# A change to a kernel

A Trainium2 kernel in Tile for eight cores. Each change is traced through the code before it is run; then its result is given, and at the end why.

## The inputs

From the reference program:

~~~python
D_MODEL = 2048
BATCH = 1
SEQ = 256
DEPTH = 1
HEAD_DIM = 64
NSA_HEADS = 16
NSA_KV_HEADS = 2
NSA_HPG = NSA_HEADS // NSA_KV_HEADS
CMP_LEN = 32
CMP_STRIDE = 16
CMP_HIDDEN = 128
SLC_BLOCK = 64
N_SELECT = 16
NSA_WINDOW = 512
FORCE_BONUS = 1e4
SWA_HEADS = 16
SWA_KV_HEADS = 2
SWA_HPG = SWA_HEADS // SWA_KV_HEADS
SWA_WINDOW = 128
REL_BUCKETS = 32
REL_EXACT = 16
REL_MAX_DIST = 2048
PEER_HEADS = 8
PEER_NKEYS = 128
PEER_EXPERTS = PEER_NKEYS * PEER_NKEYS
PEER_QDIM = 256
PEER_TOPK = 16
PEER_CHUNK = 128
Q_BLOCK = 128
NEG = -1e30
RMS_EPS = 1e-6
NSA_Q_W = NSA_HEADS * HEAD_DIM
NSA_KV_W = NSA_KV_HEADS * HEAD_DIM
NSA_GATE_W = NSA_HEADS * 3
SWA_Q_W = SWA_HEADS * HEAD_DIM
SWA_KV_W = SWA_KV_HEADS * HEAD_DIM
MIX_WIDTH = NSA_Q_W + SWA_Q_W
PROJ_SPLITS = (NSA_Q_W, NSA_KV_W, NSA_KV_W, NSA_KV_W, NSA_KV_W, NSA_KV_W, NSA_KV_W, NSA_GATE_W, SWA_Q_W, SWA_KV_W, SWA_KV_W)
PROJ_WIDTH = sum(PROJ_SPLITS)
SLC_OFFSETS = (-1, 0, 1, 2, 3)
_drawn_inputs = setup_float32
def setup_float32(seed: int = 0) -> dict:
    key = jax.random.key(0)
    ks = jax.random.split(key, 18)
    def nrm(k, shape, s):
        return jax.random.normal(k, shape, jnp.float32) * s
    return {
        'x': nrm(ks[0], (BATCH, SEQ, D_MODEL), 1.0),
        'attn_norm': 1.0 + nrm(ks[1], (DEPTH, D_MODEL), 0.02),
        'w_in': nrm(ks[2], (DEPTH, D_MODEL, PROJ_WIDTH), D_MODEL ** -0.5),
        'cmp_pos_k': nrm(ks[3], (DEPTH, CMP_LEN, HEAD_DIM), 0.1),
        'cmp_w1_k': nrm(ks[4], (DEPTH, CMP_LEN * HEAD_DIM, CMP_HIDDEN), (CMP_LEN * HEAD_DIM) ** -0.5),
        'cmp_w2_k': nrm(ks[5], (DEPTH, CMP_HIDDEN, HEAD_DIM), CMP_HIDDEN ** -0.5),
        'cmp_pos_v': nrm(ks[6], (DEPTH, CMP_LEN, HEAD_DIM), 0.1),
        'cmp_w1_v': nrm(ks[7], (DEPTH, CMP_LEN * HEAD_DIM, CMP_HIDDEN), (CMP_LEN * HEAD_DIM) ** -0.5),
        'cmp_w2_v': nrm(ks[8], (DEPTH, CMP_HIDDEN, HEAD_DIM), CMP_HIDDEN ** -0.5),
        'sinks': nrm(ks[9], (DEPTH, SWA_HEADS), 0.5),
        'w_out': nrm(ks[10], (DEPTH, MIX_WIDTH, D_MODEL), MIX_WIDTH ** -0.5),
        'ffn_norm': 1.0 + nrm(ks[11], (DEPTH, D_MODEL), 0.02),
        'peer_wq': nrm(ks[12], (DEPTH, D_MODEL, PEER_HEADS * PEER_QDIM), D_MODEL ** -0.5),
        'peer_subkeys': nrm(ks[13], (DEPTH, 2, PEER_NKEYS, PEER_QDIM // 2), (PEER_QDIM // 2) ** -0.5),
        'peer_u': nrm(ks[14], (DEPTH, PEER_EXPERTS, D_MODEL), D_MODEL ** -0.5),
        'peer_v': nrm(ks[15], (DEPTH, PEER_EXPERTS, D_MODEL), (PEER_HEADS * PEER_TOPK) ** -0.5),
        'rel_bias': nrm(ks[16], (REL_BUCKETS, NSA_HEADS + SWA_HEADS), 0.5),
        'final_norm': 1.0 + nrm(ks[17], (D_MODEL,), 0.02),
    }
def setup_float32(seed=0):
    import zlib
    import numpy as np
    out = dict(_drawn_inputs(seed))
    spreads = {}
    factors = {'attn_norm': 7.101,
     'cmp_pos_k': 8.0,
     'sinks': 21.704,
     'ffn_norm': 41.139,
     'final_norm': 8.0,
     'cmp_pos_v': 8.0}
    for name, (base, spread) in spreads.items():
        noise = np.random.default_rng([zlib.crc32(name.encode()), seed]).standard_normal(out[name].shape)
        drawn = base * np.exp(spread * noise) if base else spread * noise
        out[name] = jnp.asarray(drawn.astype(out[name].dtype))
    for name, factor in factors.items():
        out[name] = (out[name] * factor).astype(out[name].dtype)
    return out
def setup_inputs():
    return {k: jnp.asarray(v).astype(jnp.bfloat16) for k, v in setup_float32(0).items()}
~~~

## The kernel

This version passes the check below. Parts that the changes do not touch are left out, as marked.

~~~python
import math
from contextlib import ExitStack
import ml_dtypes
import numpy as np
import concourse.bass as bass
from concourse import mybir
BF = mybir.dt.bfloat16
F32 = mybir.dt.float32
U16 = mybir.dt.uint16
ACT = mybir.ActivationFunctionType
ALU = mybir.AluOpType
AX = mybir.AxisListType
# ... lines 13 to 42 left out
def kernel(tc, ins, outs):
    nc = tc.nc
    out = outs[0]
    pid = nc.partition_id()
    grp = pid // 4
    sub = pid % 4
# ... lines 49 to 55 left out
    c_bk = nc.inline_tensor(bk.astype(ml_dtypes.bfloat16), name="c_bk")
# ... lines 57 to 62 left out
    def allgather(dst, src):
        with tc.collective(replica_groups=RG, shared_outs=[dst], sems=1) as cc:
            inc = cc.remote_dma_broadcast_einops(dst, src, remote_sem=cc.sems[0], repeat="R p f -> S p R f")
            cc.wait_inc(cc.sems[0], inc, acquire=[dst])
    def alltoall(dst, src, pattern):
        with tc.collective(replica_groups=RG, shared_outs=[dst], sems=1) as cc:
            inc = cc.remote_dma_broadcast_einops(dst, src, remote_sem=cc.sems[0], rearrange=pattern)
            cc.wait_inc(cc.sems[0], inc, acquire=[dst])
    V, S, T, G, SP = nc.vector, nc.scalar, nc.tensor, nc.gpsimd, nc.sync
    with ExitStack() as top:
        top.enter_context(tc.manual_schedule())
        const = top.enter_context(tc.sbuf_pool(name="const", bufs=1))
        big = top.enter_context(tc.sbuf_pool(name="big", bufs=20))
        psG = top.enter_context(tc.psum_pool(name="psG", bufs=6))
# ... lines 77 to 84 stand in the diff
        def uload(n=1, held=False):
            for _ in range(n):
                e = ustate["load"]
                if e >= 16:
                    return
                ustate["load"] += 1
                un = big.tile([128, 2048], BF, name="un", tag="uv")
# ... lines 92 to 97 stand in the diff
                h = ustate["half"]
                if h >= 32:
                    return
                ustate["half"] += 1
                e, hb = divmod(h, 2)
                if hb == 0:
                    UT.append(big.tile([128, 16, 128], BF, name="ut", tag="uv"))
                un = un_tiles[e]
                pt = psU.tile([128, 8, 128], BF, name="ptu", tag="psU")
                for k in range(8):
                    T.transpose(pt[:, k, :], un[:, 128 * (8 * hb + k) : 128 * (8 * hb + k) + 128], idb)
                dst = UT[e][:, 8 * hb : 8 * hb + 8, :]
                if engs[i % len(engs)] == "v":
                    V.tensor_copy(dst, pt[:])
                else:
                    S.copy(dst, pt[:])
        cbt = const.tile([128, 400], BF, name="cbt")
        cft = const.tile([128, 130], F32, name="cft")
        idb = cbt[:, 0:128]
# ... lines 117 to 119 left out
        idf = cft[:, 0:128]
# ... lines 121 to 126 left out
        gfin = const.tile([128, 256], BF, name="gfin")
        skT = const.tile([128, 2, 128], F32, name="skT")
        wqp = const.tile([128, 16, 256], BF, name="wqp")
        HSt = [const.tile([128, 256 + 2 * t], F32, name=f"HS{t}") for t in range(2)]
        XG = [const.tile([128, 8, 256 + 2 * t], F32, name=f"XG{t}", tag=f"xg{t}") for t in range(2)]
        def rstd_cols(ssq, n, name):
            t = const.tile([128, n], F32, name=name + "_ms")
            V.tensor_scalar(t[:], ssq, 1.0 / 2048.0, EPS, ALU.mult, ALU.add)
            r = const.tile([128, n], F32, name=name)
            G.tensor_tensor(r[:], t[:], mhalf[:, 0:n], ALU.pow)
            return r
        with ExitStack() as mx:
            mp = mx.enter_context(tc.sbuf_pool(name="mp", bufs=1))
            wk = mx.enter_context(tc.sbuf_pool(name="wk", bufs=3))
            G.memset(mhalf[:], -0.5)
            G.memset(ones_f[:], 1.0)
            rb = mp.tile([33, 4], BF, name="rb")
            G.memset(rb[32:33, :], 1.0)
            KCs = mp.tile([64, 80], F32, name="KCs")
            G.memset(KCs[:], 0.0)
            xr = mp.tile([128, 2, 2048], BF, name="xr", tag="m8c")
            xv = ins["x"][0].rearrange("(a p) d -> p a d", p=128)
            bkt = mp.tile([33, 1024], BF, name="bkt", tag="bk")
# ... lines 150 to 158 stand in the diff
                sl = slice(512 * c, 512 * c + 512)
                SP.dma_start(out=xr[:, :, sl], in_=xv[:, :, sl])
            W = ins["w_in"][0].rearrange("(k p) c -> p k c", p=128)
            wkv = mp.tile([128, 16, 256], BF, name="wkv", tag="mka")
            wq = mp.tile([128, 16, 262], BF, name="wq")
            kcol = 960 + 256 * sub + 64 * grp + (sub // 3) * (2864 - 1792)
            for half in range(2):
                ks = slice(8 * half, 8 * half + 8)
                SP.dma_start(out=wkv[:, ks, :], in_=W[:, ks, bass.ds(kcol, 256)])
            SP.dma_start(out=cft[:], in_=c_f[:, :])
            gat32 = mp.tile([128, 16], F32, name="gat32")
            gp = psU.tile([128, 16], BF, name="gp", tag="psU")
            T.transpose(gp[:], gatn[:], idb[0:16, 0:16])
            V.tensor_copy(gat32[:], gp[:])
# ... lines 173 to 175 left out
            TBr = mp.tile([128, 4, 384], BF, name="TBr", tag="tp")
            def bias_rows():
                for kind in range(2):
                    fp = psU.tile([2, 512], F32, name="fp", tag="psU")
# ... lines 180 to 246 stand in the diff
            for a in range(2):
                T.transpose(kvp[a][:], Pk[:, a, :], idf)
            vn = Pkv[:, :, 1].rearrange("p a w q -> p a q w")
            for a in range(2):
                S.copy(KSb[:, a, 0], vn[:, a])
                V.tensor_sub(KSb[:, a, 1], vn[:, a], KSb[:, a, 0])
            V.tensor_copy(KS[0:64, 0:128], kvp[0][0:64, :])
# ... lines 254 to 282 stand in the diff
                    pt = pg([128, 128], BF, name="pt3")
                    T.transpose(pt[:], skn[:, i], idb)
                    S.copy(skT[:, i, :], pt[:])
                pt = pg([128, 2], BF, name="pt5")
                T.transpose(pt[:], gfb[:], idb[0:2, 0:2])
                V.tensor_copy(gff[:], pt[:])
                for t in range(2):
                    pt = pg([128, 256], BF, name="pt4")
                    for a in range(2):
# ... lines 292 to 339 stand in the diff
            Vt = mp.tile([128, 3, 2, 2, 64], BF, name="Vt")
            G.tensor_copy(Vt[:].rearrange("p b a h d -> p b (a h d)"), KA[:].bitcast(BF)[:, bass.ds(grp * 4 + 1, 3), 256:512])
            sg = mp.tile([128, 2, 2, 3], F32, name="sg")
            o_sb = mp.tile([128, 2, 4, 64], F32, name="o_sb")
            oS = [mp.tile([128, 2, 256], BF, name=f"oS{ab}") for ab in range(2)]
            oA = [mp.tile([128, 8, 2, 256], BF, name=f"oA{ab}", tag=("m8a", "m8b")[ab]) for ab in range(2)]
            sma = mp.tile([128, 4, 3], F32, name="sma")
            mna = mp.tile([128, 4, 3], F32, name="mna")
            cfa = mp.tile([128, 4, 3], F32, name="cfa")
            units = [(1, h, a) for h in range(2) for a in range(2)] + [(0, h, a) for h in range(2) for a in range(2)]
            st = [dict() for _ in units]
            def logits(u):
                kind, h, a = units[u]
                n = 128 * (a + 1)
                j0 = 128 * (1 - a)
                d = st[u]
                q = qT[:, 2 * kind + h, 128 * a : 128 * a + 128]
                ps = pg([128, 2, 256], name="lg")
                if kind:
                    T.matmul(ps[:, 0, 0:n], q, kT[:, 2, 0:n], start=True, stop=True)
                else:
                    T.matmul(ps[:, :, 0:n], q, kT[:, 0:2, 0:n], start=True, stop=True)
                p = wk.tile([128, 2, 256], BF, name="p")
                d["p"] = p
                bias = TB[:, 2 * kind + h, j0 : j0 + n]
                if kind:
                    mn = wk.tile([128, 1], F32, name="mnb")
                    sm = wk.tile([128, 2], F32, name="smb")
                    d["sm"] = sm
                    V.tensor_tensor_reduce(ps[:, 0, 0:n], ps[:, 0, 0:n], bias, -1.0, nsnk[:, h : h + 1], ALU.add, ALU.min, mn[:])
                    S.activation(p[:, 0, 0:n], ps[:, 0, 0:n], ACT.Exp, bias=mn[:], scale=-1.0, accum_out=sm[:, 0:1])
                    S.activation(sm[:, 1:2], nsnk[:, h : h + 1], ACT.Exp, bias=mn[:], scale=-1.0)
                else:
                    for br in range(2):
                        mn = mna[:, u - 4, 1 + br : 2 + br]
                        V.tensor_tensor_reduce(ps[:, br, 0:n], ps[:, br, 0:n], bias, -1.0, BIG, ALU.add, ALU.min, mn)
                    for br in range(2):
                        mn = mna[:, u - 4, 1 + br : 2 + br]
                        S.activation(p[:, br, 0:n], ps[:, br, 0:n], ACT.Exp, bias=mn, scale=-1.0, accum_out=sma[:, u - 4, 1 + br : 2 + br])
            def ptrans(u):
                kind, h, a = units[u]
                d = st[u]
                pt = pg([128, 2, 2, 128], BF, name="pta")
                pT = wk.tile([128, 2, 2, 128], BF, name="pTa")
                d["pT"] = pT
                nb = 1 if kind else 2
                for br in range(nb):
                    for s in range(a + 1):
                        T.transpose(pt[:, br, s, :], d["p"][:, br, 128 * s : 128 * s + 128], idb)
                cp = S.copy if (kind or a == 0) else V.tensor_copy
                cp(pT[:, 0:nb, 0 : a + 1, :], pt[:, 0:nb, 0 : a + 1, :])
            def pvm(u):
                kind, h, a = units[u]
                d = st[u]
                nb = 1 if kind else 2
                pv = pg([128, 2, 64], name="pv")
                for br in range(nb):
                    for s in range(a + 1):
                        for hl in range(2):
                            T.matmul(pv[:, br, :], d["pT"][:, br, s, :], Vt[:, 2 if kind else br, s, hl, :], start=(s == 0 and hl == 0), stop=(s == a and hl == 1))
                o = o_sb[:, a, 2 * kind + h, :]
                if kind:
                    rs = wk.tile([128, 1], F32, name="rsb")
                    V.tensor_add(rs[:], d["sm"][:, 0:1], d["sm"][:, 1:2])
                    V.reciprocal(rs[:], rs[:])
                    V.tensor_scalar(o, pv[:, 0, :], rs[:], None, ALU.mult)
                else:
# ... lines 407 to 413 stand in the diff
                for a in range(2):
                    T.transpose(po[:, 128 * a : 128 * a + 128], o_sb[:, a, 2 * ab : 2 * ab + 2, :].rearrange("p h d -> p (h d)"), idf)
                S.copy(oS[ab][:, 0, :], po[:])
                V.tensor_sub(oS[ab][:, 1, :], po[:], oS[ab][:, 0, :])
                allgather(oA[ab][:].rearrange("p r h f -> p r (h f)"), oS[ab][:].rearrange("p h f -> p (h f)"))
# ... lines 419 to 423 left out
            def compress1():
                hp = pg([128, 2, 2, 16], name="hp")
                for i in range(2):
                    for j in range(8):
                        for w in range(2):
                            T.matmul(hp[:, i], w1[:, i, j, w, :], X2[:, i, j, w], start=(j == 0 and w == 0), stop=(j == 7 and w == 1))
# ... lines 430 to 435 left out
                V.tensor_tensor(z[:], z[:], zc[:, :, 0, 15:16].to_broadcast([128, 2, 15]), ALU.add)
                V.tensor_mul(z2[:], z[:], z[:])
                V.tensor_scalar(z2[:], z2[:], 0.044715, 1.0, ALU.mult, ALU.add)
                V.tensor_mul(z2[:], z2[:], z[:])
                S.activation(z2[:], z2[:], ACT.Tanh, scale=math.sqrt(2.0 / math.pi))
                V.scalar_tensor_tensor(hh[:], z2[:], 1.0, z[:], ALU.add, ALU.mult)
                V.tensor_scalar(w2f[:, 0, :].rearrange("p (w q) -> p w q", w=2), w2[:, 0, :].rearrange("p (q w) -> p w q", w=2), 0.5, None, ALU.mult)
                V.tensor_scalar(w2f[:, 1, :], w2[:, 1, :], 0.5, None, ALU.mult)
                return hh
            def compress2(hh):
                cp = pg([64, 128], name="cp")
                T.matmul(cp[:, 0:15], w2f[:, 0, :], hh[:, 0, :], start=True, stop=True)
                T.matmul(cp[0:15, 64:128], hh[:, 1, :], w2f[:, 1, :], start=True, stop=True)
# ... lines 449 to 454 left out
            c0 = cfa[:, :, 0]
            def cmp_logits():
                V.tensor_copy(kcT[:], KC[0:64, bass.ds(grp * 4, 1), 0:15].rearrange("p o f -> p (o f)"))
                G.tensor_copy(vcc[:].rearrange("p h d -> p (h d)"), KC[:].bitcast(BF)[0:15, bass.ds(grp * 4, 1), 32:160].rearrange("p o f -> p (o f)"))
                lgc = pg([128, 4, 16], name="lgc")
                for u in range(4):
                    _, h, a = units[4 + u]
                    T.matmul(lgc[:, u, 0:15], qT[:, h, 128 * a : 128 * a + 128], kcT[:], start=True, stop=True)
                for u in range(4):
                    _, h, a = units[4 + u]
                    j0 = 31 + 128 * (1 - a)
                    V.tensor_tensor_reduce(lgc[:, u, 0:15], lgc[:, u, 0:15], TB[:, h, j0 : j0 + 225 : 16], -1.0, BIG, ALU.add, ALU.min, mna[:, u, 0:1])
                for u in range(4):
                    S.activation(pc[:, u, 0:15], lgc[:, u, 0:15], ACT.Exp, bias=mna[:, u, 0:1], scale=-1.0, accum_out=sma[:, u, 0:1])
            def cmp_trans():
                ptc = pg([16, 4, 128], BF, name="ptc")
                for u in range(4):
                    T.transpose(ptc[0:15, u, :], pc[:, u, 0:15], idb)
                S.copy(pTc[0:15], ptc[0:15])
                V.reciprocal(c0, sma[:, :, 0])
                V.tensor_mul(c0.rearrange("p (h a) -> p h a", h=2), c0.rearrange("p (h a) -> p h a", h=2), sg[:, :, :, 0].rearrange("p a h -> p h a"))
                V.tensor_scalar(c0[:, 0::2], c0[:, 0::2], rowok, None, ALU.mult)
            def cmp_pv():
                pvc = pg([128, 4, 64], name="pvc")
                for u in range(4):
                    for hl in range(2):
                        T.matmul(pvc[:, u, :], pTc[0:15, u, :], vcc[:, hl, :], start=hl == 0, stop=hl == 1)
# ... lines 482 to 522 stand in the diff
                HSv = HSt[t][:, 0:256].bitcast(BF).rearrange("p (h f) -> p h f", h=2)
                V.tensor_add(hT[:, t, :], hps[t][:], xTs[:, t, :])
                S.mul(HSv[:, 0, :], hT[:, t, :], gff[:, t : t + 1])
                V.scalar_tensor_tensor(HSv[:, 1, :], hT[:, t, :], gff[:, t : t + 1], HSv[:, 0, :], ALU.mult, ALU.subtract)
                S.activation(hsq[:, t, :], hT[:, t, :], ACT.Square)
                if t == 1:
                    sp = pg([128, 2], name="sp")
                    for a in range(2):
                        for tt in range(2):
# ... lines 532 to 537 stand in the diff
            XGv = [XG[t][:, :, 0:256].bitcast(BF).rearrange("p r (h f) -> p r h f", h=2) for t in range(2)]
            hN = fp_.tile([128, 2, 256], F32, name="hN")
            for a in range(2):
                ph = pg([128, 256], name="ph")
                for t in range(2):
                    T.transpose(ph[:, 128 * t : 128 * t + 128], hT[:, t, 128 * a : 128 * a + 128], idf)
# ... lines 544 to 550 stand in the diff
            def qmm(t, half):
                for r in range(8):
                    for hl in range(2):
                        T.matmul(qps[half][:], wqp[:, 2 * r + t, 128 * half : 128 * half + 128], XGv[t][:, r, hl, :], start=(t == 0 and r == 0 and hl == 0), stop=(t == 1 and r == 7 and hl == 1))
            qmm(0, 0)
            qmm(0, 1)
            ss2 = fp_.tile([128, 2], F32, name="ss2")
            V.tensor_reduce(ss2[:], XG[1][:, :, 256:258].rearrange("p r a -> p a r"), AX.X, ALU.add)
            rstd2 = rstd_cols(ss2[:], 2, "rstd2")
            bc = pg([128, 256], name="bc")
            qmm(1, 0)
            S.copy(qh[:, 0, :], qps[0][:])
            for a in range(2):
                dg = rk.tile([128, 128], F32, name="dg")
                V.tensor_scalar(dg[:], idf, rstd2[:, a : a + 1], None, ALU.mult)
                T.matmul(bc[:, 128 * a : 128 * a + 128], ones_f[:], dg[:], start=True, stop=True)
            qmm(1, 1)
            S.copy(qh[:, 1, :], qps[1][:])
            rbc = fp_.tile([128, 256], BF, name="rbc")
            S.copy(rbc[:], bc[:])
            XN = fp_.tile([128, 16, 256], BF, name="XN")
            XNv = XN[:].rearrange("p (r t) f -> p t r f", t=2)
            for r in range(4):
                for t in range(2):
                    V.tensor_tensor(XNv[:, t, 2 * r : 2 * r + 2], XGv[t][:, 2 * r : 2 * r + 2, 0, :], rbc[:].unsqueeze(1).to_broadcast([128, 2, 256]), ALU.mult)
            Gt = fp_.tile([128, 16, 256], BF, name="Gt")
            def hmm(e):
                Hp = pg([128, 256], name="Hp")
                for k in range(16):
                    T.matmul(Hp[:], UT[e][:, k, :], XN[:, k, :], start=k == 0, stop=k == 15)
                S.activation(Gt[:, e, :], Hp[:], ACT.Gelu_apprx_tanh)
            Vv = ins["peer_v"][0].rearrange("(e p) d -> p e d", p=128)
            VV = []
            def vload(n):
                for _ in range(n):
                    if len(VV) < 16:
                        vt = big.tile([128, 2048], BF, name="vt", tag="uv")
                        SP.dma_start(out=vt[:], in_=Vv[:, len(VV), :])
                        VV.append(vt)
            sps = {}
            def scores(a):
                sps[a] = pg([128, 256], name="sps")
                for half in range(2):
# ... lines 594 to 645 left out
            def exchange_keys(a, pk):
                kp = pg([16, 3, 128], name="kp")
                for i in range(3):
                    T.transpose(kp[:, i, :], pk[:, i, :], idf)
# ... lines 650 to 652 left out
            def onehots(a):
# ... lines 654 to 656 left out
                V.tensor_tensor(E1[a][:], E1[a][:], kb[:, 2, :].unsqueeze(1).to_broadcast([128, 128, 16]), ALU.mult)
                V.tensor_tensor(E2[a][:], io16[:], kb[:, 1, :].unsqueeze(1).to_broadcast([128, 128, 16]), ALU.is_equal)
            def gates(a):
                for g in range(4):
                    ap_ = pg([128, 4, 128], name="ap_")
                    for i in range(4):
                        T.matmul(ap_[:, i, :], E2[a][:, :, 4 * g + i], E1[a][:, :, 4 * g + i], start=True, stop=True)
                    dst = SAt[:, a, :, 4 * g : 4 * g + 4].rearrange("p e t -> p t e")
                    (V.tensor_copy if g % 2 else S.copy)(dst, ap_[:])
                alltoall(RA[a][:].rearrange("p r e t -> p r (e t)"), SAt[:, a].rearrange("p (s e) t -> p s (e t)", s=8), "R p S f -> S p R f")
            def weigh(a):
                for g in range(4):
                    es = slice(4 * g, 4 * g + 4)
                    gv = Gt[:, es, 128 * a : 128 * a + 128].rearrange("p e (r t) -> p e r t", r=8)
                    V.tensor_tensor(gv, gv, RA[a][:, :, es, :].rearrange("p r e t -> p e r t"), ALU.mult)
# ... lines 672 to 674 left out
            for e in range(16):
# ... lines 676 to 679 left out
                    onehots(0)
                    exchange_keys(1, pk1)
                if e == 12:
                    gates(0)
                    onehots(1)
# ... lines 685 to 693 stand in the diff
            FSb = fp_.tile([128, 96], F32, name="FSb")
            FSc = fp_.tile([128, 33], F32, name="FSc")
            FAa = const.tile([128, 8, 129], F32, name="FAa", tag="xg0")
            FAb = const.tile([128, 8, 96], F32, name="FAb", tag="xg1")
# ... lines 698 to 704 left out
            def vmm(u):
                a, pc_ = divmod(u, 4)
                last = u == 7
                ops = [pg([128, 4 if last else 8, 64], name="op_") for _ in range(2 if last else 1)]
                for i, op_ in enumerate(ops):
                    for e in range(16):
                        rhs = VV[e][:].rearrange("p (s c f) -> p s c f", s=8, c=4)[:, 4 * i : 4 * i + 4 if last else 8, pc_, :]
                        T.matmul(op_[:], Gt[:, e, 128 * a : 128 * a + 128], rhs, start=e == 0, stop=e == 15)
                return ops
            def vsend(u, op_):
                if len(op_) == 1:
                    S.copy(OSt[:, u], op_[0][:])
                else:
                    V.tensor_copy(OSt[:, u, 0:4], op_[0][:])
                    S.copy(OSt[:, u, 4:8], op_[1][:])
                alltoall(ORt[:, u], OSt[:, u], "R p S f -> S p R f")
            def vsum(u):
                a, pc_ = divmod(u, 4)
                y0 = y0t[:, u, :]
                V.tensor_reduce(y0, ORt[:, u].rearrange("p r f -> p f r"), AX.X, ALU.add)
                V.tensor_add(y0, y0, hN[:, a, 64 * pc_ : 64 * pc_ + 64])
                S.activation(jk[:], y0, ACT.Square, accum_out=ssp[:, a, pc_ : pc_ + 1])
# ... lines 727 to 732 left out
                V.tensor_tensor(dst.bitcast(BF), y0, gfin[:, 64 * pc_ : 64 * pc_ + 64], ALU.mult)
                if pc_ == 3:
                    fs = FSc[:, 32:33] if a else FSa[:, 128:129]
                    V.tensor_reduce(fs, ssp[:, a, :], AX.X, ALU.add)
# ... lines 737 to 740 left out
            def store(a, parts, r3):
                rows = slice(128 * a, 128 * a + 128)
                for q in range(2):
                    rs = slice(4 * q, 4 * q + 4)
                    for FA, n, off in parts:
                        src = FA[:, rs, 0 : n // 2].bitcast(BF)
# ... lines 747 to 770 left out
~~~

## The check

Each version is built for the chip and then run in the instruction-level simulator with its race detector on. The run must end, and the outputs must be finite and agree with the reference within bounds. A version can fail by a data race, a semaphore race, a deadlock, NaN or inf, wrong values, a read of memory that it has not written, or a refusal by the build. The simulator fills memory that was never written with NaN and refuses most reads of bytes that still belong to an earlier tile. Tile gives a tile its slot at its first write; tiles of one tag take their slots in the order in which the code first writes them, while other ready work may be reordered; a deadlock over slots is found when the kernel is built. The race detector takes semaphore waits and drains, with what follows from them, as order. Queue order serves between TensorE's matmuls and transposes, except in the row-tile case below; on another engine it does not order a compute instruction's write after an earlier compute instruction's read, whatever the distance. It also counts as data races, when nothing orders them, two engines on one PSUM bank and 32-partition quadrant, reads included; two matmuls from different row tiles of one tiling mode into one bank and quadrant; and two Pool instructions in which different Q7 cores both read or both write the same 16 partitions, the cores being counted from each operand's start partition. A wait on an engine's compute instruction covers its earlier compute instructions. Most reads of SBUF or PSUM bytes last written under another tensor's name are refused, padding included.

## Change 1, to the kernel above

~~~diff
--- before.py
+++ after.py
@@ -77,8 +77,11 @@
         psU = top.enter_context(tc.psum_pool(name="psU", bufs=2))
         def pg(shape, dtype=F32, name="pg"):
             return psG.tile(shape, dtype, name=name, tag="pg")
-        def hold(ap):
-            G.memset(ap, 0.0)
+        def hold(ap, after=None):
+            if after is None:
+                G.memset(ap, 0.0)
+            else:
+                G.tensor_copy(ap, after)
         Uv = ins["peer_u"][0].rearrange("(e p) d -> p e d", p=128)
         UT, un_tiles = [], {}
         ustate = {"load": 0, "half": 0}
@@ -92,6 +95,7 @@
                 un_tiles[e] = un
                 if held:
                     hold(un[0:1, 0:1])
+                    held = False
                 SP.dma_start(out=un[:], in_=Uv[:, e, :])
         def ufill(n, engs="va"):
             for i in range(n):
@@ -150,9 +154,9 @@
             gatn = mp.tile([16, 128], BF, name="gatn")
             S.dma_start(out=cbt[:], in_=c_bf[:, :])
             S.dma_start(out=gatn[:], in_=ins["attn_norm"][0].rearrange("(k p) -> k p", p=128))
-            S.dma_start(out=rb[0:32, 0:2], in_=ins["rel_bias"][:, bass.ds(pid * 2, 2)])
-            S.dma_start(out=rb[0:32, 2:4], in_=ins["rel_bias"][:, bass.ds(pid * 2 + 16, 2)])
-            S.dma_start(out=bkt[:], in_=c_bk[:, :])
+            G.dma_start(out=rb[0:32, 0:2], in_=ins["rel_bias"][:, bass.ds(pid * 2, 2)])
+            G.dma_start(out=rb[0:32, 2:4], in_=ins["rel_bias"][:, bass.ds(pid * 2 + 16, 2)])
+            G.dma_start(out=bkt[:], in_=c_bk[:, :])
             ssp0 = mp.tile([128, 2, 4], F32, name="ssp0")
             junk = [pg([128, 512], F32, name=f"junk{a}") for a in range(2)]
             for c in range(4):
@@ -180,67 +184,70 @@
                     T.matmul(fp[:], rb[:, 2 * kind : 2 * kind + 2], bkt[:, 512 * kind : 512 * kind + 512], start=True, stop=True)
                     S.copy(frs[:, kind, :], fp[:])
                 SP.dma_start(out=f_scr[:, :].rearrange("(k h) f -> h k f", h=2), in_=frs[:])
-            def wqload(half):
-                ks = slice(8 * half, 8 * half + 8)
-                SP.dma_start(out=wq[:, ks, 0:128], in_=W[:, ks, bass.ds(pid * 128, 128)])
-                SP.dma_start(out=wq[:, ks, 128:256], in_=W[:, ks, bass.ds(pid * 128 + 1840, 128)])
+            def wqload(c0, c1, col):
+                for half in range(2):
+                    ks = slice(8 * half, 8 * half + 8)
+                    SP.dma_start(out=wq[:, ks, c0:c1], in_=W[:, ks, bass.ds(col, c1 - c0)])
             xh = mp.tile([128, 16, 256], BF, name="xh", tag="m8a")
             xl = mp.tile([128, 16, 256], BF, name="xl", tag="m8b")
-            pkv = [None, None]
+            pts = []
             def xt(b):
                 pt = pg([128, 4, 256], BF, name="pt")
+                pts.append(pt)
                 for kk in range(4):
                     k = 4 * b + kk
                     for a in range(2):
                         T.transpose(pt[:, kk, 128 * a : 128 * a + 128], xr[:, a, 128 * k : 128 * k + 128], idb)
+            def xhi(b):
+                for kk in range(4):
+                    S.mul(xh[:, 4 * b + kk, :], pts[b][:, kk, :], gat32[:, 4 * b + kk : 4 * b + kk + 1])
+            def xlo(b):
+                for k in range(4 * b, 4 * b + 4):
+                    V.scalar_tensor_tensor(xl[:, k, :], pts[b][:, k - 4 * b, :], gat32[:, k : k + 1], xh[:, k, :], ALU.mult, ALU.subtract)
+            def sq(a, b):
                 sl = slice(512 * b, 512 * b + 512)
-                for kk in range(4):
-                    k = 4 * b + kk
-                    S.mul(xh[:, k, :], pt[:, kk, :], gat32[:, k : k + 1])
-                S.activation(junk[0][:], xr[:, 0, sl], ACT.Square, accum_out=ssp0[:, 0, b : b + 1])
-                V.tensor_tensor_reduce(junk[1][:], xr[:, 1, sl], xr[:, 1, sl], 1.0, 0.0, ALU.mult, ALU.add, ssp0[:, 1, b : b + 1])
-                for kk in range(4):
-                    k = 4 * b + kk
-                    V.scalar_tensor_tensor(xl[:, k, :], pt[:, kk, :], gat32[:, k : k + 1], xh[:, k, :], ALU.mult, ALU.subtract)
-            def kvproj(b):
-                for k in range(4 * b, 4 * b + 4):
-                    rhs = wkv[:, k, :].rearrange("p (i d) -> p i d", d=64)[:, 1::2, :]
+                acc = ssp0[:, a, b : b + 1]
+                if a == 0:
+                    S.activation(junk[0][:], xr[:, 0, sl], ACT.Square, accum_out=acc)
+                else:
+                    V.tensor_tensor_reduce(junk[1][:], xr[:, 1, sl], xr[:, 1, sl], 1.0, 0.0, ALU.mult, ALU.add, acc)
+            def project(ps, c0, c1, k0, k1, kv=False):
+                for k in range(k0, k1):
+                    rhs = wkv[:, k, :].rearrange("p (i d) -> p i d", d=64)[:, 1::2, :] if kv else wq[:, k, c0:c1]
                     for i, src in enumerate((xh, xl)):
                         for a in range(2):
-                            T.matmul(pkv[a][:], src[:, k, 128 * a : 128 * a + 128], rhs, start=(k == 0 and i == 0), stop=(k == 15 and i == 1))
-            xt(0)
-            xt(1)
-            xt(2)
+                            T.matmul(ps[a][:], src[:, k, 128 * a : 128 * a + 128], rhs, start=(k == 0 and i == 0), stop=(k == 15 and i == 1))
+            snk = mp.tile([128, 2], BF, name="snk")
+            wqload(134, 262, pid * 128 + 1840)
+            wqload(0, 128, pid * 128)
+            SP.dma_start(out=wq[:, :, 128:134], in_=W[:, :, bass.ds(pid * 6 + 1792, 6)])
+            SP.dma_start(out=snk[:], in_=ins["sinks"][0:1, bass.ds(pid * 2, 2)].broadcast_to([128, 2]))
+            for b in range(4):
+                xt(b)
+            sq(0, 0)
+            for b in range(3):
+                sq(1, b)
+            for b in range(4):
+                xhi(b)
+                xlo(b)
+            sq(1, 3)
+            for b in range(1, 4):
+                sq(0, b)
             bias_rows()
-            wqload(0)
             SP.dma_start(out=TBr[:], in_=bass.AP(f_scr, 0, [[1, 128], [512, 4], [1, 384]]))
-            wqload(1)
-            SP.dma_start(out=wq[:, :, 256:262], in_=W[:, :, bass.ds(pid * 6 + 1792, 6)])
-            xt(3)
             pkv = [pg([128, 2, 64], name="pkv") for _ in range(2)]
-            for b in range(4):
-                kvproj(b)
+            pqb = [pg([128, 128], name="pqb") for _ in range(2)]
+            project(pkv, 0, 0, 0, 12, True)
+            project(pqb, 134, 262, 0, 4)
+            project(pkv, 0, 0, 12, 16, True)
+            project(pqb, 134, 262, 4, 8)
             ssq = mp.tile([128, 2], F32, name="ssq")
             V.tensor_reduce(ssq[:], ssp0[:], AX.X, ALU.add)
             rstd = rstd_cols(ssq[:], 2, "rstd")
-            w1 = mp.tile([128, 2, 8, 2, 128], BF, name="w1")
-            w2 = mp.tile([128, 2, 64], BF, name="w2")
-            posn = mp.tile([8, 2, 256], BF, name="posn")
-            snk = mp.tile([128, 2], BF, name="snk")
-            skn = mp.tile([128, 2, 128], BF, name="skn")
-            gfb = mp.tile([2, 128], BF, name="gfb")
-            xs = mp.tile([128, 2, 256], BF, name="xs")
-            pq = [pg([128, 262], name="pq") for _ in range(2)]
-            def qproj(b):
-                for k in range(4 * b, 4 * b + 4):
-                    for i, src in enumerate((xh, xl)):
-                        for a in range(2):
-                            T.matmul(pq[a][:], src[:, k, 128 * a : 128 * a + 128], wq[:, k, :], start=(k == 0 and i == 0), stop=(k == 15 and i == 1))
             Pk = mp.tile([128, 2, 128], F32, name="Pk")
             Pkv = Pk[:].rearrange("p a (i w q) -> p a i w q", i=2, w=2)
             S.mul(Pkv[:, 0], pkv[0][:].rearrange("p i (q w) -> p i w q", w=2), rstd[:, 0:1])
             V.tensor_scalar(Pkv[:, 1], pkv[1][:].rearrange("p i (q w) -> p i w q", w=2), rstd[:, 1:2], None, ALU.mult)
-            qproj(0)
             KS = mp.tile([128, 256], F32, name="KS")
             KSb = KS[:, 128:256].bitcast(BF).rearrange("p (a h q w) -> p a h q w", a=2, h=2, w=2)
             kvp = [pg([128, 128], name="kvp") for _ in range(2)]
@@ -254,29 +261,28 @@
             S.copy(KS[64:128, 0:128], kvp[1][0:64, :])
             KA = mp.tile([128, 8, 256], F32, name="KA", tag="mka")
             allgather(KA[:], KS[:])
+            w1 = mp.tile([128, 2, 8, 2, 128], BF, name="w1")
+            w2 = mp.tile([128, 2, 64], BF, name="w2")
+            posn = mp.tile([8, 2, 256], BF, name="posn")
+            skn = mp.tile([128, 2, 128], BF, name="skn")
+            gfb = mp.tile([2, 128], BF, name="gfb")
+            xs = mp.tile([128, 2, 256], BF, name="xs")
             hold(posn[0:1, 0, 0:1])
             for i, s in enumerate("kv"):
                 SP.dma_start(out=posn[:, i], in_=ins["cmp_pos_" + s][0].rearrange("(j l) d -> j (l d)", l=4))
-            SP.dma_start(out=snk[:], in_=ins["sinks"][0:1, bass.ds(pid * 2, 2)].broadcast_to([128, 2]))
+            for i, s in enumerate("kv"):
+                SP.dma_start(out=w1[:, i], in_=ins["cmp_w1_" + s][0].rearrange("(j l q two) c -> (l q) j (two c)", l=4, q=32, two=2))
             for i, s in enumerate("kv"):
                 SP.dma_start(out=w2[:, i], in_=ins["cmp_w2_" + s][0])
+            uload(3)
             SP.dma_start(out=skn[:], in_=ins["peer_subkeys"][0].rearrange("s n d -> n s d"))
             SP.dma_start(out=gfb[:], in_=ins["ffn_norm"][0].rearrange("(k p) -> k p", p=128))
             SP.dma_start(out=xs[:], in_=ins["x"][0][:, bass.ds(pid * 256, 256)].rearrange("(a p) d -> p a d", p=128))
-            for i, s in enumerate("kv"):
-                SP.dma_start(out=w1[:, i], in_=ins["cmp_w1_" + s][0].rearrange("(j l q two) c -> (l q) j (two c)", l=4, q=32, two=2))
             kvhl = mp.tile([128, 2, 256], BF, name="kvhl")
             for a in range(2):
                 sl = slice(128 * a, 128 * a + 128)
                 S.copy(kvhl[:, 0, sl], kvp[a][:])
                 V.tensor_sub(kvhl[:, 1, sl], kvp[a][:], kvhl[:, 0, sl])
-            uload(4)
-            wo = mp.tile([128, 16, 256], BF, name="wo", tag="m8c")
-            SP.dma_start(out=wo[:], in_=ins["w_out"][0].rearrange("(k p) c -> p k c", p=128))
-            uload(2)
-            SP.dma_start(out=wqp[:], in_=ins["peer_wq"][0].rearrange("(k p) c -> p k c", p=128))
-            SP.dma_start(out=gfin[:], in_=ins["final_norm"][None, :].broadcast_to([128, 256]))
-            uload(2)
             xTs = mp.tile([128, 2, 256], F32, name="xTs")
             def small_transposes():
                 for i in range(2):
@@ -292,48 +298,50 @@
                         T.transpose(pt[:, 128 * a : 128 * a + 128], xs[:, a, 128 * t : 128 * t + 128], idb)
                     S.copy(xTs[:, t, :], pt[:])
             X2 = mp.tile([128, 2, 8, 2, 2, 16], BF, name="X2", tag="x2")
-            pp = psU.tile([128, 2, 2, 8], BF, name="pp", tag="psU")
-            for i in range(2):
-                for w in range(2):
-                    T.transpose(pp[:, i, w, :], posn[:, i, w::2], idb[0:8, 0:8])
             G.memset(X2[:, :, :, :, 1, 15], 0.0)
-            V.tensor_copy(X2[:, :, :, :, 0, 15], pp[:].rearrange("p i w j -> p i j w"))
-            for i in range(2):
-                for w in range(2):
-                    for l in range(4):
-                        b0 = kvhl[64 * i + 32 * w : 64 * i + 32 * w + 32, :, l:256]
-                        src = bass.AP(b0.tensor, b0.offset, [b0.ap[0], [4, 8], [256, 2], [16, 15]])
-                        (S.copy if l == 3 else V.tensor_copy)(X2[32 * l : 32 * l + 32, i, :, w, :, 0:15], src)
-            qproj(1)
-            small_transposes()
-            qproj(2)
-            qproj(3)
+            def taps():
+                for i in range(2):
+                    for w in range(2):
+                        for l in range(4):
+                            b0 = kvhl[64 * i + 32 * w : 64 * i + 32 * w + 32, :, l:256]
+                            src = bass.AP(b0.tensor, b0.offset, [b0.ap[0], [4, 8], [256, 2], [16, 15]])
+                            (S.copy if l == 3 else V.tensor_copy)(X2[32 * l : 32 * l + 32, i, :, w, :, 0:15], src)
+                pp = psU.tile([128, 2, 2, 8], BF, name="pp", tag="psU")
+                for i in range(2):
+                    for w in range(2):
+                        T.transpose(pp[:, i, w, :], posn[:, i, w::2], idb[0:8, 0:8])
+                V.tensor_copy(X2[:, :, :, :, 0, 15], pp[:].rearrange("p i w j -> p i j w"))
+            project(pqb, 134, 262, 8, 16)
+            nsnk = mp.tile([128, 2], F32, name="nsnk")
+            V.tensor_scalar(nsnk[:], snk[:], -1.0, None, ALU.mult)
+            rs8 = mp.tile([128, 2], F32, name="rs8")
+            V.tensor_scalar(rs8[:], rstd[:], 0.125, None, ALU.mult)
+            Pq = mp.tile([128, 2, 2, 128], F32, name="Pq")
+            Pqv = Pq[:].rearrange("p a b (h w q) -> p a b h w q", h=2, w=2)
+            qT = mp.tile([64, 4, 256], F32, name="qT")
+            def qscale(ab, pq):
+                for a in range(2):
+                    src = pq[a][:, 0:128].rearrange("p (h q w) -> p h w q", q=32, w=2)
+                    if a:
+                        S.mul(Pqv[:, a, ab], src, rs8[:, a : a + 1])
+                    else:
+                        V.tensor_scalar(Pqv[:, a, ab], src, rs8[:, a : a + 1], None, ALU.mult)
+            def qtrans(ab):
+                for a in range(2):
+                    qp = pg([128, 128], name="qp")
+                    T.transpose(qp[:], Pq[:, a, ab, :], idf)
+                    for i in range(2):
+                        (S.copy if a else V.tensor_copy)(qT[:, 2 * ab + i, 128 * a : 128 * a + 128], qp[64 * i : 64 * i + 64, :])
             TB = mp.tile([128, 4, 384], BF, name="TB")
+            qscale(1, pqb)
             for c in range(3):
                 tbp = pg([128, 512], name="tbp")
                 T.matmul(tbp[:], flip, TBr[:].rearrange("p h j -> p (h j)")[:, 512 * c : 512 * c + 512], start=True, stop=True)
-                (S.copy if c % 2 else V.tensor_copy)(TB[:].rearrange("p h j -> p (h j)")[:, 512 * c : 512 * c + 512], tbp[:])
-            nsnk = mp.tile([128, 2], F32, name="nsnk")
-            V.tensor_scalar(nsnk[:], snk[:], -1.0, None, ALU.mult)
-            Pq = mp.tile([128, 2, 2, 128], F32, name="Pq", tag="tp")
-            Pqv = Pq[:].rearrange("p a b (h w q) -> p a (b h) w q", h=2, w=2)
-            gz = mp.tile([128, 2, 6], F32, name="gz")
-            for a in range(2):
-                src = pq[a][:, 0:256].rearrange("p (h q w) -> p h w q", q=32, w=2)
-                if a:
-                    S.mul(Pqv[:, a], src, rs8[:, a : a + 1])
-                else:
-                    rs8 = mp.tile([128, 2], F32, name="rs8")
-                    V.tensor_scalar(rs8[:], rstd[:], 0.125, None, ALU.mult)
-                    V.tensor_scalar(Pqv[:, a], src, rs8[:, a : a + 1], None, ALU.mult)
-                V.tensor_scalar(gz[:, a, :], pq[a][:, 256:262], rstd[:, a : a + 1], 0.5, ALU.mult, ALU.mult)
-            qT = mp.tile([64, 4, 256], F32, name="qT")
-            for ab in (1, 0):
-                qp = pg([128, 256], name="qp")
-                for a in range(2):
-                    T.transpose(qp[:, 128 * a : 128 * a + 128], Pq[:, a, ab, :], idf)
-                for i in range(2):
-                    (V.tensor_copy if ab else S.copy)(qT[:, 2 * ab + i, :], qp[64 * i : 64 * i + 64, :])
+                (V.tensor_copy if c == 1 else S.copy)(TB[:].rearrange("p h j -> p (h j)")[:, 512 * c : 512 * c + 512], tbp[:])
+            pqa = [pg([128, 134], name="pqa") for _ in range(2)]
+            project(pqa, 0, 134, 0, 6)
+            qtrans(1)
+            project(pqa, 0, 134, 6, 16)
             kT = mp.tile([64, 3, 256], F32, name="kT", tag="bk")
             V.tensor_copy(kT[:, :, 0:128], KA[0:64, bass.ds(grp * 4 + 1, 3), 0:128])
             S.copy(kT[:, :, 128:256], KA[64:128, bass.ds(grp * 4 + 1, 3), 0:128])
@@ -407,7 +415,7 @@
                     c = cfa[:, u - 4, 1:3]
                     V.reciprocal(c, sma[:, u - 4, 1:3])
                     V.tensor_mul(c, c, sg[:, a, h, 1:3])
-                    V.tensor_scalar(o, pv[:, 0, :], c[:, 0:1], None, ALU.mult)
+                    V.scalar_tensor_tensor(o, pv[:, 0, :], c[:, 0:1], o, ALU.mult, ALU.add)
                     V.scalar_tensor_tensor(o, pv[:, 1, :], c[:, 1:2], o, ALU.mult, ALU.add)
             def send_o(ab):
                 po = pg([128, 256], name="po")
@@ -482,41 +490,65 @@
                 for u in range(4):
                     _, h, a = units[4 + u]
                     o = o_sb[:, a, h, :]
-                    V.scalar_tensor_tensor(o, pvc[:, u, :], cfa[:, u, 0:1], o, ALU.mult, ALU.add)
+                    V.tensor_scalar(o, pvc[:, u, :], cfa[:, u, 0:1], None, ALU.mult)
             logits(0)
+            logits(1)
+            gz = mp.tile([128, 2, 6], F32, name="gz")
+            qscale(0, pqa)
+            for a in range(2):
+                V.tensor_scalar(gz[:, a, :], pqa[a][:, 128:134], rstd[:, a : a + 1], 0.5, ALU.mult, ALU.mult)
+            ptrans(0)
+            qtrans(0)
+            logits(2)
+            taps()
+            ptrans(1)
+            pvm(0)
+            logits(3)
             hh = compress1()
-            logits(1)
+            ptrans(2)
+            pvm(1)
+            logits(4)
             compress2(hh)
+            wo = mp.tile([128, 16, 256], BF, name="wo", tag="m8c")
+            hold(wo[0:1, 0, 0:1])
+            SP.dma_start(out=wo[:], in_=ins["w_out"][0].rearrange("(k p) c -> p k c", p=128))
+            uload(2)
             gt = mp.tile([128, 2, 6], F32, name="gt")
             S.activation(gt[:], gz[:], ACT.Tanh)
             V.tensor_scalar(sg[:].rearrange("p a h g -> p a (h g)"), gt[:], 0.5, 0.5, ALU.mult, ALU.add)
-            for u in range(2, 8):
-                logits(u)
-                ptrans(u - 2)
-                if u >= 3:
-                    pvm(u - 3)
-                if u == 7:
-                    send_o(1)
-                ufill(2, "av")
-                uload(1)
+            ptrans(3)
+            pvm(2)
+            logits(5)
+            pvm(3)
+            send_o(1)
+            uload(2, True)
+            ptrans(4)
+            logits(6)
+            cmp_logits()
+            ptrans(5)
+            logits(7)
+            cmp_trans()
             ptrans(6)
+            cmp_pv()
+            pvm(4)
             pvm(5)
-            cmp_logits()
             ptrans(7)
             pvm(6)
-            cmp_trans()
+            small_transposes()
             pvm(7)
-            cmp_pv()
             send_o(0)
             hps = [pg([128, 256], name="hps") for _ in range(2)]
             def hproj(ab, t):
                 for r in range(8):
                     for hl in range(2):
                         T.matmul(hps[t][:], wo[:, 8 * ab + r, 128 * t : 128 * t + 128], oA[ab][:, r, hl, :], start=(ab == 1 and r == 0 and hl == 0), stop=(ab == 0 and r == 7 and hl == 1))
+            hold(wqp[0:1, 0, 0:1])
+            SP.dma_start(out=wqp[:], in_=ins["peer_wq"][0].rearrange("(k p) c -> p k c", p=128))
+            SP.dma_start(out=gfin[:], in_=ins["final_norm"][None, :].broadcast_to([128, 256]))
+            uload(3)
             hproj(1, 0)
             hproj(1, 1)
-            ufill(2)
-            uload(4)
+            ufill(4)
             hsq = mp.tile([128, 2, 256], F32, name="hsq", tag="x2")
             for t in range(2):
                 hproj(0, t)
@@ -532,6 +564,9 @@
                             T.matmul(sp[:, a : a + 1], hsq[:, tt, 128 * a : 128 * a + 128], onec, start=tt == 0, stop=tt == 1)
                     V.tensor_copy(HSt[1][:, 256:258], sp[:])
                 allgather(XG[t][:], HSt[t][:])
+                if t == 0:
+                    uload(1, True)
+                    ufill(3)
         with ExitStack() as fx:
             fp_ = fx.enter_context(tc.sbuf_pool(name="ffn", bufs=1))
             rk = fx.enter_context(tc.sbuf_pool(name="rk", bufs=2))
@@ -544,7 +579,8 @@
                 S.copy(hN[:, a, :], ph[:])
             io16 = fp_.tile([128, 128, 16], BF, name="io16")
             V.tensor_copy(io16[:], iota128.unsqueeze(2).to_broadcast([128, 128, 16]))
-            ufill(6)
+            ufill(8)
+            uload(1, True)
             uload(16)
             qh = fp_.tile([128, 2, 256], F32, name="qh")
             qps = [pg([128, 256], name="qp2") for _ in range(2)]
@@ -685,9 +721,9 @@
                 if e == 15:
                     gates(1)
                 while ustate["half"] < min(32, 2 * e + 6):
-                    ufill(1, "a" if e % 2 else "v")
+                    ufill(1, "a")
                 hmm(e)
-                vload(1)
+                vload(2)
             vload(16)
             weigh(0)
             FSa = fp_.tile([128, 129], F32, name="FSa")
~~~

### Trace

1. Hunks in order.
 - `hold` gains `after`, and `uload` clears `held` after its first tile. This touches tag "uv".
 - `rb` and `bkt` loads move from the S queue to the G queue.
 - The projection is rebuilt. `wqload(c0, c1, col)` permutes the columns of `wq`; `pts` keeps four "pg" tiles; `sq`, `xhi`, `xlo` and `project` are split out; `pkv` and `pqb` are used.
 - Small loads and `uload` calls are rearranged.
 - `taps`, `qscale` and `qtrans` are made. `Pq` loses tag "tp", and `pq` is split into `pqa` and `pqb`.
 - `pvm` accumulates on `o`, while `cmp_pv` now overwrites `o`.
 - The attention order changes. `wo` and `wqp` are held and loaded late, and the `ufill` counts change.
 - `ufill(6)` becomes `ufill(8)`, with a held `uload(1, True)` after it.
 - In the expert loop, copies go to S only and `vload(1)` becomes `vload(2)`. This touches tag "uv" (20 slots) and tag "psU" (2 slots).

2. `hold(ap, after)`: no printed call passes `after`, so the `G.tensor_copy` branch is not reached in the printed lines. `held = False` means only the first tile of a call gets its memset. The DMA of 128x2048 then overwrites that byte pair. This closes.

3. `rb` through G: the destination is rows 0 to 31, and `G.memset(rb[32:33, :], 1.0)` writes row 32. The matmul in `bias_rows` reads all 33 rows, and both writers precede it in the code under the same name. Plain DMAs are legal on that queue. This closes.

4. Columns of `wq`. Cols 134:262 come from `pid * 128 + 1840`, cols 0:128 from `pid * 128`, and cols 128:134 from `pid * 6 + 1792`. `pqb` reads 134:262, which is the old 128:256 content. `pqa` reads 0:134, whose columns 128:134 are the gates, as `gz` reads them. For `c1 - c0`, 262-134 = 128, which fits. This closes.

5. "pg" has 6 slots: `junk` takes 2 and `pts` takes 4. Are four of them free when `pkv` and `pqb` come? `xlo(b)` is the last reader of each `pts` tile, and all four precede the allocation. `sq` ends the `junk` tiles. Next, `kvp` brings the count to at most pkv 2 + pqb 2 + kvp 2 = 6. `pkv` ends at the two scalings into `Pk`, and `kvp` at `kvhl`. `pqb` ends at `qscale(1, pqb)`. `tbp`, `pqa`, `qp` and two `lg` tiles then fit, since `pqa` ends at `qscale(0, pqa)` and the `gz` lines. This closes.

6. `qscale`: `Pqv[:, a, ab]` has shape p h w q, and the source view also has h w q. `qtrans(ab)` writes `qT[:, 2 * ab + i, 128 * a ...]` from partitions 64i. Units 0 to 3 have kind 1 and read indices 2 and 3, written by `qtrans(1)` before `logits(0)`. Units 4 to 7 read 0 and 1, written by `qtrans(0)` before `logits(4)`. This closes.

7. `o` for units 4 to 7: is it written before the add? `cmp_pv()` stands before `pvm(4)`, and its `V.tensor_scalar(o, ...)` is the first write. Its factor `cfa[:, u, 0:1]` is finished in `cmp_trans`, after `sg`. `pvm(4)` writes columns 1:3 only. This closes.

8. Tags m8a and m8b: `oA[1]` is first written at `send_o(1)`, after `project(pqa, 0, 134, 6, 16)` last read `xl`. `wo` on m8c follows the last readers of `xr`. This closes.

9. Counts for "uv". Loads: `uload(3)`, 2, 2 and 3 give 10; t == 0 adds 1 for 11; `uload(1, True)` gives 12; `uload(16)` stops at 16. Halves: `ufill(4)` gives 4, `ufill(3)` gives 7, `ufill(8)` gives 15. So h = 14 is the last half before the loop: un0 to un6 are fully read, un7 is half read, and UT0 to UT7 are created. Live at loop entry: un7 to un15 are 9 and UT0 to UT7 are 8, so 17 of 20. Any `ufill` in the left-out lines would shift this; step 12 deals with that.

10. The loop by hand. `hmm(e)` frees UT[e], then `vload(2)` asks for two tiles that live until `vmm`, after the loop.
 - e=0: 17-1+2 = 18.
 - e=1: 19.
 - e=2: 20.
 - e=3: 21 wanted, so VV7 waits for `hmm(4)`. That only reads UT4, which is ready, so there is progress.
 - e=5: the bound `2 * e + 6` is 16, so h = 15 runs, needs no new UT, and frees un7.
 - e=6: the bound is 18, so UT8 is requested. First writes are in code order, so VV0 to VV11 come before it.

 With un8 to un15 (8) and VV0 to VV11 (12), all 20 slots are taken even if `hmm(0)` to `hmm(7)` are done. Is UT8 stuck? The transposes of h = 16 and h = 17 read un8 into two "psU" tiles and write no UT. Both fit the two bufs, so un8 is released before the copy `S.copy(dst, pt[:])` first writes UT8. UT8 can take that slot, so a suspicion of deadlock at UT8 alone is not proven if `hmm(7)` may be taken ahead.

11. Continue with the most favourable order. Live: un9 to un15 (7), VV0 to VV11 (12), UT8 (1), so 20. Next in code order are VV12 and VV13 (e=6), then UT9 (e=7). `hmm(8)`, if taken early, frees UT8 for VV12. The transposes of h = 18 and 19 fill both "psU" tiles and free un9 for VV13. Now live are un10 to un15 (6) and VV0 to VV13 (14), which is 20. UT9 needs a slot for the copies of h = 18 and 19.
 - A VV tile is not released, because its reader `vmm` needs all of `Gt`, hence `hmm(9)`, hence UT9.
 - un10 is released only after the h = 20 and 21 transposes. These need "psU" tiles, which the UT9 copies must empty.

 Neither can move, so this is a cycle. In strict program order it is worse: `hmm(7)` stands behind the h = 18 transposes, which wait for "psU", held by the UT8 copies.

12. Could unseen `ufill` calls rescue it? Take 20 halves at entry: un10 to un15 (6) and UT0 to UT9. `vload(2)` asks for all of VV0 to VV15 by e=7, before UT10 at e=8. 6+16 = 22, and the h = 20 and 21 transposes free only un10, leaving 5+16 = 21 before UT10. h = 22 is blocked on "psU". The cycle is the same, so several unseen fills would be needed to escape. With the old `vload(1)` and 20 halves, each trip freed as many tiles as it took, so the count at the end of each trip stayed at 16.

13. Remaining: `ufill(1, "a")` only moves copies to S. `Pq` without a tag adds 2 KiB per partition, and the total cannot be formed. `hold(wqp...)` is followed by its full DMA.

14. Weighing: the data flow of attention and projections closed in steps 2 to 8. The one fault found is the slot cycle among `un`, `UT` and `VV` at e=6 to 7, with two "psU" tiles full. It holds on every allowed order of the printed lines and is met while slots are being assigned at build. The forecast is a deadlock over slots of tag "uv".

Verdict before the run: it deadlocks (chance of passing: 6 in 100).

### Result

The version deadlocked.

~~~text
concourse.bass_interp.DeadlockException: Deadlock detected!
Tile ptu_1604 (needed by I-1605, InstMatmult from kernel.py::112) is waiting for a slot of tag 'psU' of pool 'psU' (bufs=2); all of that tag's slots are held by ptu_1561, ptu_1571.
Tile ut_1560 (needed by I-1570, InstTensorCopy from kernel.py::117) is waiting for a slot of tag 'uv' of pool 'big' (bufs=20); all of that tag's slots are held by un_1028, un_1196, un_1199, un_1201, un_1203, un_1205, un_927, ut_1185, vt_1380, vt_1382, vt_1402, vt_1404, vt_1424, vt_1426, vt_1446, vt_1448, vt_1468, vt_1470, vt_1556, vt_1558.
If the tiles on a line above must be live at the same time, raise bufs= for their tag or give some of them another tag.
Core 0, ins I-1580, InstTensorCopy from kernel.py::117 deadlocked waiting for instruction I-1570, InstTensorCopy from kernel.py::117 to start in instruction I-1580
Core 0, ins I-1598, InstActivation from kernel.py::617 deadlocked waiting for instruction I-1580, InstTensorCopy from kernel.py::117 to start in instruction I-1598
Core 0, ins I-1600, InstDMACopy from kernel.py::624 deadlocked waiting for instruction I-1570, InstTensorCopy from kernel.py::117 to start in instruction I-1600
Core 0, ins I-1602, InstDMACopy from kernel.py::624 deadlocked waiting for instruction I-1600, InstDMACopy from kernel.py::624 to start in instruction I-1602
Core 0, ins I-1606, InstMatmult from kernel.py::112 deadlocked waiting for instruction I-1605, InstMatmult from kernel.py::112 to start in instruction I-1606
Core 0, ins I-1607, InstMatmult from kernel.py::112 deadlocked waiting for instruction I-1606, InstMatmult from kernel.py::112 to start in instruction I-1607
Core 0, ins I-1608, InstMatmult from kernel.py::112 deadlocked waiting for instruction I-1606, InstMatmult from /
~~~

## Trying a fix

Step 11's strict-order case: un9 to un15, UT7 (`ut_1185`) and VV0 to VV11 hold 20 slots. `ut_1560` is UT8; `ptu_1604`, half 18, waits behind `ptu_1561` and `ptu_1571`, ahead of `hmm(7)`. `vload(2)` caused it; its lead over the trips must stay within the spare slots.

~~~diff
--- before.py
+++ after.py
@@ -724,5 +724,5 @@
                     ufill(1, "a")
                 hmm(e)
-                vload(2)
+                vload(2 if e < 2 else 1)
             vload(16)
             weigh(0)
~~~

With two extra V tiles, the count reaches 19 after e=1 and stays there through e=4. From e=5 each trip ends at 18 and the next UT raises it to 19, below 20. Each UT copy then finds a slot and empties its "psU" tile. Double loading survives in two trips. The build stopped while the instructions were being ordered, so a race or a wrong value may still show. Chance of passing: 77 in 100.

The patched version passed the check.

The run confirms that two double loads fit in the 20 slots; no race or wrong value showed, and the patched version was not run on a chip. It cures the fault and gives up the doubled load from e=2 on. "From e=5 each trip ends at 18" is false at the end: all V tiles are loaded at e=13, so e=14 ends at 17 and e=15 at 16. More `bufs` for `big` is another place, untested.

## Why change 1 failed

The stated check gives the rule: first writes of one tag keep code order, so a long-lived tile written earlier in the code takes the freed slot. The reader that would free another must not stand behind work that waits for the blocked tile. Before the change `vload(1)` took one tile per trip, for the one that `hmm(e)` returned, so, with each tile counted at its place in the code, the count never rose above its level at loop entry by more than one.

On a chip. The build stops while the instructions are being ordered, so no program exists and nothing reaches a chip.

The trace in hindsight. The forecast was right, and step 11's last sentence decided it: `hmm(7)` stands behind the h = 18 transposes.

Step 10's "UT8 can take that slot" holds only if `hmm(7)` is taken ahead. In the order met, the slots of un8 and UT6 go to VV10 and VV11 while UT7 is still held. Step 11's walk on to UT9 was therefore not the order met.

Steps 9 and 12 left open whether unseen `ufill` calls shift the count. The tiles that the message lists agree with step 9's 15 halves. The patched version passed, so no second fault was hidden behind this one.

To carry over. When a loop's prefetch rate is raised on a tag shared with tiles it still fills, count live tiles trip by trip in first-write order, and check whether the reader that frees the next slot stands behind work waiting on a second full tag.
